# A change to a kernel

A Trainium2 kernel in Tile. Each change is traced through the code before it is run; then its result is given, and at the end why.

## The inputs

From the reference program:

~~~python
D_MODEL = 1024
BATCH = 1
SEQ = 1024
DEPTH = 1
SSM_D_INNER = D_MODEL
SSM_HEAD_DIM = 64
SSM_HEADS = SSM_D_INNER // SSM_HEAD_DIM
SSM_GROUPS = 4
SSM_D_STATE = 128
SSM_CONV = 4
SSM_CHUNK = 128
SSM_CONV_DIM = SSM_D_INNER + 2 * SSM_GROUPS * SSM_D_STATE
SB_HEAD_DIM = 128
SB_HEADS = 4
SB_QBLK = 128
NSA_HEAD_DIM = 64
NSA_Q_HEADS = 8
NSA_KV_HEADS = 2
CMP_STRIDE = 16
CMP_LEN = 2 * CMP_STRIDE
SEL_BLOCK = 64
N_SEL = 8
WINDOW = 512
NSA_QBLK = 32
D_FF = 11 * D_MODEL // 4
FFN_CONV = 3
NORM_EPS = 1e-6
NEG = -1e30
BIG = 1e30
IN_SPLIT_SIZES = (SSM_D_INNER, SSM_CONV_DIM, SSM_HEADS, 3 * SB_HEADS * SB_HEAD_DIM,
                  NSA_Q_HEADS * NSA_HEAD_DIM, 6 * NSA_KV_HEADS * NSA_HEAD_DIM, 3 * NSA_Q_HEADS, 3 * D_MODEL)
D_IN = sum(IN_SPLIT_SIZES)
kernel_name = "hybrid_ssd_stickbreak_nsa_block"
~~~

The reference program's inputs, by name, type and shape:

~~~text
x: float32 [1, 1024, 1024]
pre_mix_norm: float32 [1, 1024]
w_in: float32 [1, 1024, 9000]
ssm_conv_w: float32 [1, 4, 2048]
ssm_conv_b: float32 [1, 2048]
ssm_dt_bias: float32 [1, 16]
ssm_a_log: float32 [1, 16]
ssm_d: float32 [1, 16]
ssm_norm: float32 [1, 1024]
cmp_pos_k: float32 [1, 32, 64]
cmp_w1_k: float32 [1, 2048, 64]
cmp_w2_k: float32 [1, 64, 64]
cmp_pos_v: float32 [1, 32, 64]
cmp_w1_v: float32 [1, 2048, 64]
cmp_w2_v: float32 [1, 64, 64]
w_br_ssm: float32 [1, 1024, 1024]
w_br_sb: float32 [1, 512, 1024]
w_br_nsa: float32 [1, 512, 1024]
w_out: float32 [1, 1024, 1024]
post_mix_norm: float32 [1, 1024]
pre_ffn_norm: float32 [1, 1024]
ffn_w_up: float32 [1, 1024, 5632]
ffn_conv_w: float32 [1, 3, 5632]
ffn_conv_b: float32 [1, 5632]
ffn_w_down: float32 [1, 2816, 1024]
post_ffn_norm: float32 [1, 1024]
~~~

## The kernel

This version passes the check below. Parts that the changes do not touch are left out, as marked.

~~~python
import itertools
from contextlib import ExitStack, nullcontext
import numpy as np
import concourse.bass as bass
import concourse.tile as tile
from concourse import mybir
from concourse._compat import with_exitstack
F32 = mybir.dt.float32
R32 = mybir.dt.float32r
BF = mybir.dt.bfloat16
AF = mybir.ActivationFunctionType
OP = mybir.AluOpType
AX = mybir.AxisListType.X
PSUM = bass.MemoryType.PSUM
DRAM = bass.MemoryType.DRAM
# ... lines 16 to 22 left out
PV_PRE, PV_FFN, PV_SSM, PV_D, PV_CW, PV_CB, PV_FW, PV_FB, PV_PM, PV_PF = np.cumsum(
    [0, 8, 8, 8, 8, 64, 16, 132, 44, 8]).tolist()
PV_N = PV_PF + 8
C_TI, C_MD, C_ME, C_TS, C_NT, C_SM = [128 * i for i in range(6)]
C_N = 7 * 128
SWAP = 32, 127
def consts():
# ... lines 30 to 33 left out
    key[list(SWAP)] = SWAP[::-1]
# ... lines 35 to 63 left out
    bias = b.reshape(2, 4, 8, 128, 64).transpose(0, 2, 3, 1, 4).reshape(16, 128, 256)
# ... lines 65 to 69 left out
    add = np.where(valid, np.where(forced, f(1e30), f(0)), f(NEG)).astype(f)
    fa = np.stack([fac, add], 1).reshape(8, 128, 32).transpose(1, 0, 2).reshape(128, 256)
    some = (p >= 31).astype(f)[:, None]
    return dict(c_tab=tab, c_aug=aug, c_qa=qa.reshape(128, 192), c_bias=np.ascontiguousarray(bias),
                c_fa=np.ascontiguousarray(fa), c_some=some)
def layout(a):
# ... lines 76 to 85 left out
    x = g.pop("x")[0]
# ... lines 87 to 135 left out
DOWN = [(0, 2), (2, 4)]
LAST = [(0, 512), (512, 768), (768, 1024)]
START_GATES = 1
N_GATES = 12
SB_GATES = (12, 14, 16, 18, 22, 24)
SB_LATE = 24
NSA_FILL = (2, 0)
NSA_SLOTS = 9
NSA_LAG = 3
NSA_EARLY = 32
NSA_LEAD = 0
NSA_SWITCH = (10, 1)
# ... lines 148 to 156 stand in the diff
U0_BUFS = 6
U1_BUFS = 2
SNAPS = 6
OSQ = 6
ORDER7 = (1, 2, 6, 7, 5, 4, 3)
N_FIRST = 4
SB_SLO = 1
SB_WLO = 0
O_POOL = (0, 2)
# ... lines 166 to 169 left out
def trunk(ctx: ExitStack, tc: tile.TileContext, A: dict, outT: bass.AP, dbg=None):
    nc = tc.nc
    act = nc.scalar.activation
    V, P = nc.vector, nc.gpsimd
    in_order = [False]
    def pe(f):
        def g(*a, **k):
            i = f(*a, **k)
            return tc.keep_in_program_order(i) if in_order[0] else i
        return g
    mm, tr = pe(nc.tensor.matmul), pe(nc.tensor.transpose)
    def fl(ap):
        return ap.bitcast(F32)
    cp = ctx.enter_context(tc.tile_pool(name="const", reuse_waits="tile", bufs=1))
    dram = ctx.enter_context(tc.tile_pool(name="scratch", reuse_waits="tile", bufs=1, space=DRAM))
    wp = ctx.enter_context(tc.tile_pool(name="w", reuse_waits="tile", bufs=1))
# ... lines 186 to 188 left out
    tp = mixers.enter_context(tc.tile_pool(name="tables", side="right", reuse_waits="tile", bufs=1))
# ... lines 190 to 195 left out
    ident = cp.tile([128, 128], F32, name="ident")
    tri_i = tab[:, C_TI:C_TI + 128]
# ... lines 198 to 200 left out
    def rsqrt_mean(r, v, ps, n):
        act(r, ps, AF.Ln, scale=1.0 / n, bias=eps)
        V.tensor_scalar(v, ps, 1.0 / n, EPS, op0=OP.mult, op1=OP.add)
        act(r, r, AF.Exp, scale=-0.5)
        V.tensor_tensor(v, v, r, op=OP.mult)
        V.scalar_tensor_tensor(v, v, -0.5, r, op0=OP.mult, op1=OP.mult)
        return V.scalar_tensor_tensor(r, v, 1.5, r, op0=OP.add, op1=OP.mult)
    def sigmoid(dst, src):
        act(dst, src, AF.Exp, scale=-1.0)
        act(dst, dst, AF.Ln, bias=1.0)
        act(dst, dst, AF.Exp, scale=-1.0)
    def pvc(base, i, n=1):
        return pv[:, base + i:base + i + n]
    scr = {}
    def scratch(name, shape):
        scr[name] = dram.tile(shape, F32, name=name, tag=name)
        return scr[name]
    y_d = scratch("y_d", [16 * 128, T])
    g_d = scratch("g_d", [24 * 128, T])
    x1_d = scratch("x1_d", [DM, T])
    if dbg is not None:
        dbg.update(scr)
    def load_w(src, n, tiles=None, raw=None):
# ... lines 224 to 229 left out
        for c in range(0, n, w):
            s = slice(c, c + w)
            (V if tiles else P).tensor_tensor(lo[:, s], raw[:, s], fl(hi[:, s]), op=OP.subtract)
        return hi, lo
    def fm_unit(pool, w, rhs, nk, halves=(0, 1)):
        hi, lo = w
        out = []
        for h in halves:
            ps = pool.tile([128, 512], F32, name="dense", tag="dense")
            for k in range(nk):
                s = slice(k * 128, (k + 1) * 128)
                for a, b in ((hi, 0), (hi, 1), (lo, 0)):
                    mm(ps, a[:, s], rhs(k, h)[b], start=k == 0 and a is hi and b == 0, stop=k == nk - 1 and a is lo)
            out.append(ps)
        return out
    def half_unit(pool, w, rhs, nk, h, out):
        ps = pool.tile([128, 512], F32, name="dense", tag="dense")
        out.append(ps)
        hi, lo = w
        for k in range(nk):
            s = slice(k * 128, (k + 1) * 128)
            for a, b in ((hi, 0), (hi, 1), (lo, 0)):
                mm(ps, a[:, s], rhs(k, h)[b], start=k == 0 and a is hi and b == 0, stop=k == nk - 1 and a is lo)
            yield
    def hs(h):
        return slice(h * 512, (h + 1) * 512)
    def conv(o, h, ps, taps, bias, halo):
        n = len(taps) - 1
        act(o, ps, AF.Identity, bias=bias, scale=taps[0])
# ... lines 259 to 264 left out
    st1 = ctx.enter_context(ExitStack())
    hx = ExitStack()
    hp = hx.enter_context(tc.tile_pool(name="hT", reuse_waits="tile", bufs=1))
    h_hi = hp.tile([128, 8, T], R32, name="h_hi")
    h_lo = hp.tile([128, 8, T], R32, name="h_lo")
    psd = st1.enter_context(tc.tile_pool(name="psd", reuse_waits="tile", bufs=2, space=PSUM))
    psa = st1.enter_context(tc.tile_pool(name="psa", reuse_waits="tile", bufs=1, space=PSUM))
    def h_rhs(k, h):
        s = slice(h * 512, (h + 1) * 512)
# ... lines 274 to 281 left out
    def ps_o():
        return ps_("o")
    def ps_b(dt=F32):
        return ps_("b", dt)
    def ps_tb():
        return ps_("t", BF)
    early = ExitStack()
    xp = early.enter_context(tc.tile_pool(name="xt", side="right", reuse_waits="tile", bufs=1))
# ... lines 290 to 292 left out
    tmw = start.enter_context(tc.tile_pool(name="tm_w", side="right", reuse_waits="tile", bufs=1))
    n1 = ExitStack()
    n1p = n1.enter_context(tc.tile_pool(name="n1", side="right", reuse_waits="tile", bufs=1))
# ... lines 296 to 350 left out
    def ps_d():
        return psd.tile([128, 512], F32, name="dense", tag="dense")
    def norm(h, ss):
        ps = ps_d()
        for n in range(4):
            mm(ps[:, n:n + 1], ss[:, n * 128:(n + 1) * 128], ones[:, 0:1], start=True, stop=True)
        rt, rq = [n1p.tile([128, 4], F32, name=f"r{n}", bufs=2) for n in "tq"]
        factor.append(rsqrt_mean(rt, ps[:, 4:8], ps[:, 0:4], DM))
        V.tensor_scalar(rq, rt, 0.125, None, op0=OP.mult)
        rb = n1p.tile([128, 4, 128], F32, name="rb")
        act(rb, rt[:, :, None].to_broadcast([128, 4, 128]), AF.Copy)
        r = ps_b()
        for n in range(4):
            tr(r[:, n * 128:(n + 1) * 128], rb[:, n, :], ident)
        return rq, r
# ... lines 366 to 378 left out
        for n, ps in enumerate(itertools.chain(*pss)):
# ... lines 380 to 391 left out
    def unit_steps(u, evict):
        w = load_w(A["wfm"][u], 1024)
        for h in range(2):
            ps, = fm_unit(psd, w, h_rhs, 8, halves=(h,))
            evict(h, ps)
            yield
    def fine_steps(u, evict):
        w = load_w(A["wfm"][u], 1024)
        for h in range(2):
            out = []
            yield from half_unit(psd, w, h_rhs, 8, h, out)
            evict(h, out[0])
    class Fill:
        def __init__(self, *gens):
            self.g = itertools.chain(*gens)
        def take(self, n):
            for _ in itertools.islice(self.g, n):
                pass
# ... lines 410 to 413 left out
    def weights7(wx, src0, src1, n):
        raws = []
        for m, src in enumerate((src0, src1)):
# ... lines 417 to 419 left out
            raws.append(raw)
        a11, a12, a21, a22 = [r[:, s] for r in raws for s in (slice(0, n), slice(n, 2 * n))]
# ... lines 422 to 424 left out
        P.tensor_tensor(wlo, raws[0], fl(whi), op=OP.subtract)
# ... lines 426 to 428 left out
        u3, u1, u2, u4 = [x[:, s] for x in (f31, f24) for s in (slice(0, n), slice(n, 2 * n))]
        P.tensor_tensor(u1, a21, a22, op=OP.add)
        P.tensor_tensor(u2, u1, a11, op=OP.add)
        P.tensor_tensor(u4, u2, a12, op=OP.add)
        act(h24, f24, AF.Copy)
        P.tensor_tensor(l24, f24, fl(h24), op=OP.subtract)
        P.tensor_tensor(u3, a11, a21, op=OP.add)
        act(h31, f31, AF.Copy)
        P.tensor_tensor(l31, f31, fl(h31), op=OP.subtract)
        act(ahi, a22, AF.Copy)
        P.tensor_tensor(alo, a22, fl(ahi), op=OP.subtract)
        lo, up = slice(0, n), slice(n, 2 * n)
        return {1: (whi[:, lo], wlo[:, lo]), 2: (whi[:, up], wlo[:, up]), 3: (h24[:, up], l24[:, up]),
                4: (ahi, alo), 5: (h31[:, up], l31[:, up]), 6: (h24[:, lo], l24[:, lo]), 7: (h31[:, lo], l31[:, lo])}
    def product(ps, w, rhs, q, first):
        hi, lo = w[q]
        for k, b in enumerate(rhs[q]):
            s = slice(k * 128, (k + 1) * 128)
            for n, (x, y) in enumerate(((hi, b[0]), (hi, b[1]), (lo, b[0]))):
                mm(ps, x[:, s], y, start=first and k == 0 and n == 0, stop=k == len(rhs[q]) - 1 and n == 2,
                   skip_group_check=True)
# ... lines 450 to 454 left out
    gp = hx.enter_context(tc.tile_pool(name="gp", reuse_waits="tile", bufs=2))
    def gates(j0, j1, steps=unit_steps):
        for j in range(j0, j1):
            def evict(h, ps):
                e = gp.tile([128, 512], F32, name="gate_e")
                sigmoid(e, ps)
                nc.sync.dma_start(g_d[j * 128:(j + 1) * 128, hs(h)], e)
            yield from steps(U_GATE + j, evict)
    s_d = scratch("s_d", [24 * 128, T])
    def ssm_units():
        wx = early.enter_context(tc.tile_pool(name="wx0", side="right", reuse_waits="tile", bufs=2))
        ev = early.enter_context(tc.tile_pool(name="ev", side="right", reuse_waits="tile", bufs=2))
# ... lines 467 to 485 left out
        for q, m in itertools.product(range(4), (0, 2, 1)):
            u0 = 6 * q + 2 * m
            halos = [ev.tile([128, 4], F32, name="halo", bufs=4) for _ in range(2)]
            def evict(n, h, ps):
                o = ev.tile([128, 512], F32, name="o")
                if m < 2:
                    cu = q * 4 + 2 * m + n
                    conv(o, h, ps, [pvc(PV_CW, 4 * cu + 3 - d) for d in range(4)], pvc(PV_CB, cu), halos[n])
                act(o, o if m < 2 else ps, AF.Silu)
                nc.sync.dma_start(s_d[(u0 + n) * 128:(u0 + n + 1) * 128, hs(h)], o)
            w = weights7(wx, A["wfm"][U_SSM + u0], A["wfm"][U_SSM + u0 + 1], 512)
            x, y, z, v = ps_d(), ps_s(), ps_t(), (ps_o, ps_b)[m % 2]()
# ... lines 498 to 513 left out
            product(x, w, rhs, 3, False)
            evict(0, 1, x)
    ssm_units()
    tc.keep_in_program_order(nc.scalar.preload_act_table_set(TABLE))
    early.close()
    both = ExitStack()
    keep = both.enter_context(tc.tile_pool(name="keep", side="right", reuse_waits="tile", bufs=1))
    dte = keep.tile([128, 2, 8, 16], F32, name="dte")
    dta = keep.tile([128, 8, 16], F32, name="dta")
# ... lines 523 to 529 stand in the diff
    V.tensor_copy(mask_d, tab[:, C_MD:C_MD + 128])
    nsa = ExitStack()
    nsa_stage(nc, tc, nsa, locals())
    nsa.close()
    hd = both.enter_context(tc.tile_pool(name="sb_ssd", side="right", reuse_waits="tile", bufs=2))
    def row_t(dt=F32):
        return hd.tile([128, 512], dt, name="row", bufs=26)
    def ssm_rows(q, ns, row=row_t):
        for n in ns:
            r = []
            for h in range(2):
                r.append(row())
                nc.sync.dma_start(r[h], s_d[(6 * q + n) * 128:(6 * q + n + 1) * 128, hs(h)])
            ssm[q].append(r)
# ... lines 544 to 549 left out
    lop = st2.enter_context(tc.tile_pool(name="lo", reuse_waits="tile", bufs=1))
    third = both.enter_context(tc.tile_pool(name="third", side="right", reuse_waits="tile", bufs=2))
# ... lines 552 to 564 left out
def nsa_stage(nc, tc, es, env):
    E = L(env)
    A, act, V, P, mm, tr, fl = E.A, E.act, E.V, E.P, E.mm, E.tr, E.fl
    ident, ps_s, ps_t, ps_o, ps_b, ps_tb = E.ident, E.ps_s, E.ps_t, E.ps_o, E.ps_b, E.ps_tb
    kp = es.enter_context(tc.tile_pool(name="nsa_k", reuse_waits="tile", bufs=1))
# ... lines 570 to 584 left out
    mask_e = kp.tile([128, 128], BF, name="mask_e")
    V.tensor_copy(mask_e, E.tab[:, C_ME:C_ME + 128])
    start = ExitStack()
    tmw = start.enter_context(tc.tile_pool(name="tm_w2", side="right", reuse_waits="tile", bufs=1))
    early = ExitStack()
    wk = early.enter_context(tc.tile_pool(name="nsa_w", side="right", reuse_waits="tile", bufs=1))
    ks_ = ExitStack()
    kt = ks_.enter_context(tc.tile_pool(name="nsa_kt", side="right", reuse_waits="tile", bufs=1))
# ... lines 593 to 603 left out
    ck = ck_.enter_context(tc.tile_pool(name="cmp", reuse_waits="tile", bufs=1))
    pos = ck.tile([128, 2, 2, 8, 2], F32, name="pos")
    nc.sync.dma_start(pos.rearrange("p s b l q -> p (s b l q)"), A["pos"])
    half = [slice(0, 64), slice(64, 128)]
    for s in range(2):
# ... lines 609 to 614 left out
        def evict(h, ps):
            for b, g, q in itertools.product(range(2), range(2), range(2)):
                V.tensor_tensor(kk[b][half[q], :, g * 64 + h * 32:g * 64 + (h + 1) * 32],
                                ps[half[g]].rearrange("p (c l q) -> p q l c", l=8, q=2)[:, q],
                                pos[half[g], s, b, :, q, None].to_broadcast([64, 8, 32]), op=OP.add)
        for _ in E.unit_steps(E.U_CMP + s, evict):
            pass
        ph = ps_o()
# ... lines 623 to 625 left out
        e = ck.tile([128, 64], F32, name="ce", bufs=2)
        E.sigmoid(e[:127], ph[:127, :64])
        V.tensor_tensor(e[:127], ph[:127, :64], e[:127], op=OP.mult)
        pt = ps_b()
        tr(pt[:64, :127], e[:127], ident[:127, :127])
        ht = ck.tile([64, 2, 2, 64], F32, name="ht", bufs=2)
        V.memset(ht, 0.0)
        for d in range(2):
            V.tensor_copy(ht[:, :, d, 1:64], pt[:64, :128].rearrange("p (g n) -> p g n", g=2)[:, :, :63])
        pk = ps_b()
# ... lines 636 to 641 left out
        for g in range(2):
            dst = (KC if s == 0 else VC)[g]
            P.memset(dst, 0.0)
# ... lines 645 to 647 left out
    kg = es.enter_context(tc.tile_pool(name="nsa_kg", reuse_waits="tile", bufs=1))
# ... lines 649 to 651 left out
    kx = kx_.enter_context(tc.tile_pool(name="nsa_kx", reuse_waits="tile", bufs=1))
    k_d = [E.dram.tile([192, T], F32, name=f"k_d{a}", tag=f"k_d{a}") for a in range(2)]
# ... lines 654 to 683 left out
    fill = E.Fill(E.gates(START_GATES, N_GATES, E.fine_steps))
# ... lines 685 to 692 left out
    act(da, da, AF.Exp, scale=-1.0)
    act(da, da, AF.Ln, bias=1.0)
# ... lines 695 to 701 left out
    wk = es.enter_context(tc.tile_pool(name="nsa_q", reuse_waits="tile", bufs=2))
# ... lines 703 to 705 left out
    def compressed(g, i):
# ... lines 707 to 717 left out
        ps = pq[:, 256:]
        for a in range(2):
            mm(ps[:, a * 128:(a + 1) * 128], qT[:, a, :], KC[g], start=True, stop=True)
        bias = wk.tile([128, 256], F32, name="cbias")
# ... lines 722 to 724 left out
        V.tensor_tensor(ps, ps, bias, op=OP.add)
# ... lines 726 to 754 left out
        pt = ps_b()
# ... lines 756 to 760 left out
        po = pt[:, 256:]
# ... lines 762 to 782 left out
    def maxima(g, i):
# ... lines 784 to 787 left out
        for h in range(4):
            for a in range(2):
# ... lines 790 to 792 left out
                for n, (c0, c1) in enumerate(parts):
# ... lines 794 to 796 left out
                    last = c1 == hi
# ... lines 798 to 804 left out
                    yield
        pz = ps_t()
        p3 = pz[:, :256].bitcast(BF)
        m = pz[:, 256:264].rearrange("p (h a) -> p h a", a=2)
        V.tensor_reduce(m, mx, axis=AX, op=OP.max)
# ... lines 810 to 813 left out
        for _ in range(MM_LAG):
            yield
        for h in range(4):
            tr(p3[96:128, h * 128:(h + 1) * 128], MM[:, h, :], ident_b)
        V.tensor_copy(Q1[96:128, :], p3[96:128])
    def attend():
        run = []
        def score(g, i, a, kb):
            Q1, Q2, _ = res[g, i]
            pz = ps_s()
            ks = slice(kb * 128, (kb + 1) * 128)
# ... lines 825 to 827 left out
            act(w.rearrange("p h q -> p (h q)"), pz, AF.Exp)
            if kb == i:
                P.affine_select(w, w, pattern=[[0, 4], [1, 128]], compare_op=OP.is_ge, fill=0.0, base=0,
                                channel_multiplier=-1)
            elif a == 1 and kb == i - 4:
                P.affine_select(w, w, pattern=[[0, 4], [-1, 128]], compare_op=OP.is_ge, fill=0.0, base=-1,
# ... lines 834 to 838 left out
            P.tensor_tensor(lo, wf, fl(hi), op=OP.subtract)
            return hi, lo
        def value(w, g, i, a, kb):
            k0 = max(0, i - 4) if a else 0
            if kb == k0:
                po[0] = ps_o()
            hi, lo = w
            mm(po[0][:65], V_hi[:, kb, a, g], hi, start=kb == k0, stop=False)
            mm(po[0][:65], V_lo[:, kb, a, g], hi, start=False, stop=False)
            mm(po[0][:65], V_hi[:, kb, a, g], lo, start=False, stop=kb == i)
            if kb == i:
                oT = wk.tile([128, 512], F32, name="oT", bufs=2)
                act(oT[:65], po[0][:65], AF.Copy)
                later.append((1, lambda: merge(oT, g, i, a)))
        def merge(oT, g, i, a):
            y = res[g, i][2]
            pb = ps_s()
            pbv = pb[:, :4 * 66].rearrange("p (h d) -> p h d", h=4)
            for h in range(4):
                tr(pbv[:, h, 0:65], oT[:65, h * 128:(h + 1) * 128], ident[:65, :65])
# ... lines 859 to 861 left out
            V.tensor_tensor(pbv[:, :, 0:64], pbv[:, :, 0:64], f[:, :, None].to_broadcast([128, 4, 64]), op=OP.mult)
            V.tensor_tensor(y, y, pbv[:, :, 0:64], op=OP.add)
            if a == 1:
                later.append((2, lambda: finish(g, i, y)))
        def finish(g, i, y):
            pt = ps_s()
            yf = y.rearrange("p h d -> p (h d)")
            for a in range(2):
                tr(pt[:, a * 128:(a + 1) * 128], yf[:, a * 128:(a + 1) * 128], ident)
            yT = wk.tile([128, 2, 128], F32, name="yT", bufs=1)
            act(yT.rearrange("p a b -> p (a b)"), pt[:, :256], AF.Copy)
            r0 = (12 + 2 * g) * 128
            nc.sync.dma_start(E.y_d[r0:r0 + 256, i * 128:(i + 1) * 128].rearrange("(a p) q -> p a q", p=128), yT)
        po, later, wait = [None], [], []
        while True:
            b = yield
            now = [f for n, f in later if n == 0]
            later[:] = [(n - 1, f) for n, f in later if n > 0]
            wait.append(b and (score(*b), *b))
            for f in now:
                f()
            b = yield
            if len(wait) > NSA_LAG:
                b = wait.pop(0)
# ... lines 886 to 889 left out
    E.in_order[0] = True
    att = attend()
    next(att)
    for n in range(-2, 17):
# ... lines 894 to 904 left out
        blocks = [None] * lead + [next(it) if (m + 1) * nb // cnt > m * nb // cnt else None for m in range(cnt)]
# ... lines 906 to 908 left out
        for m, b in enumerate(blocks):
# ... lines 910 to 914 left out
            idle = next(ga, 0) == 0
            ready = n != 7 or m >= NSA_SWITCH[0]
            if ready:
                idle = next(gb, 0) == 0 and idle
            fill.take(NSA_FILL[0] if b is None else NSA_FILL[1] + idle)
            next(att)
            if ready:
                next(gb, 0)
        for _ in itertools.chain(ga, gb):
            pass
    df = E.dta.rearrange("p c h -> p (c h)")
    ps = ps_b()
    for n, lhs in enumerate((E.tri_i, E.ones, E.tab[:, C_TS:C_TS + 128])):
        mm(ps[:, n * 128:(n + 1) * 128], lhs, df, start=True, stop=True)
    fc = "p c h -> p (c h)"
    act(E.acu.rearrange(fc), ps[:, :128], AF.Copy)
    act(E.eac.rearrange(fc), ps[:, :128], AF.Exp)
    act(E.eend.rearrange(fc), ps[:, 128:256], AF.Exp)
    te = E.dte[:, 1].rearrange(fc)
    act(te, ps[:, 256:384], AF.Exp)
    V.tensor_tensor(te, te, E.dte[:, 0].rearrange(fc), op=OP.mult)
# ... lines 936 to 942 stand in the diff
    E = L(env)
# ... lines 944 to 950 stand in the diff
        def ev_q(c, ps):
            act(q_hi[c], ps, AF.Copy, scale=SB_SCALE)
            V.scalar_tensor_tensor(q_lo[c], ps, SB_SCALE, fl(q_hi[c]), op0=OP.mult, op1=OP.subtract)
        def ev_k(c, ps):
            act(k_hi[c], ps, AF.Copy)
            V.tensor_tensor(k_lo[c], ps, fl(k_hi[c]), op=OP.subtract)
            hi, lo, src = [x.rearrange("p (t k) -> p t k", k=128) for x in (k_hi[c], k_lo[c], ps)]
            for m, n in (SWAP, SWAP[::-1]):
                act(hi[:, :, m], src[:, :, n], AF.Copy)
                V.tensor_tensor(lo[:, :, m], src[:, :, n], fl(hi[:, :, m]), op=OP.subtract)
        def ev_v(c, ps):
# ... lines 962 to 964 left out
            for m, n in (SWAP, SWAP[::-1]):
                act(vs[:, :, m], src[:, :, n], AF.Copy)
            pt = E.psd.tile([128, 512], F32, name="dense", tag="dense")
            for j in range(4):
                s = slice(j * 128, (j + 1) * 128)
                tr(pt[:, s], vT[:, s], ident)
            act(v_hi[c], pt, AF.Copy)
            V.tensor_tensor(v_lo[c], pt, fl(v_hi[c]), op=OP.subtract)
        for n, ev in enumerate((ev_q, ev_k, ev_v)):
# ... lines 974 to 980 stand in the diff
        def cols(kb):
            j = kb - 4 * c
            return j, min(max(j, 0) * 128, 256), slice(kb % 4 * 128, (kb % 4 + 1) * 128)
        def strict(x, kb):
            j, c0, _ = cols(kb)
            if j >= 0:
                dg = slice(c0, (j + 1) * 128)
                V.tensor_tensor(x[:, dg], x[:, dg], E.sb_mask[:, 256 - (dg.stop - c0):], op=OP.min)
        def score(kb):
# ... lines 990 to 997 left out
            act(a[:, c0:], a[:, c0:], AF.Exp)
            act(a[:, c0:], a[:, c0:], AF.Ln, bias=1.0)
# ... lines 1000 to 1003 left out
            st[kb] = pz, a, z
        def carry(kb):
            _, c0, _ = cols(kb)
            pz, a, _ = st[kb]
            if kb < top:
                b0 = cols(kb + 1)[1]
                row = a[SWAP[0]:SWAP[0] + 1, b0:]
                V.tensor_tensor(row, row, st[kb + 1][0][0:1, b0:], op=OP.subtract)
            s_hi = tl("s_hi", R32)
            s_lo = tl("s_lo", R32)
            act(s_hi[:, c0:], a[:, c0:], AF.Copy)
            (P if SB_SLO else V).tensor_tensor(s_lo[:, c0:], a[:, c0:], fl(s_hi[:, c0:]), op=OP.subtract)
            mm(pz[:, c0:], E.neg_tri_r, s_hi[:, c0:], start=True, stop=False)
            mm(pz[:, c0:], E.neg_tri_r, s_lo[:, c0:], start=False, stop=True)
        def value(kb):
            _, c0, ks = cols(kb)
            pz, _, z = st[kb]
            V.tensor_tensor(z[:, c0:], z[:, c0:], pz[:, c0:], op=OP.add)
            act(z[:, c0:], z[:, c0:], AF.Exp)
            strict(z, kb)
            w_hi = tl("w_hi", R32)
            w_lo = tl("w_lo", R32)
            act(w_hi[:, c0:], z[:, c0:], AF.Copy)
            (P if SB_WLO else V).tensor_tensor(w_lo[:, c0:], z[:, c0:], fl(w_hi[:, c0:]), op=OP.subtract)
            for n, (l, r) in enumerate(((v_hi, w_hi), (v_lo, w_hi), (v_hi, w_lo))):
                last[0] = mm(po[:, c0:], l[kb // 4][:, ks], r[:, c0:], start=kb == top and n == 0, stop=kb == 0 and n == 2,
                   skip_group_check=True)
        for n in range(top + 3):
            for f, m in ((carry, n - 1), (value, n - 2), (score, n)):
# ... lines 1033 to 1039 stand in the diff
        gens = [chain(h, 1, ps_s, ps_o, *qkv), chain(h, 0, ps_t, ps_b, *qkv)]
        n = m = i = 0
        while gens:
            for x in list(gens):
                if len(gens) == 2 and x is gens[1] and n % 2:
                    continue
                if next(x, 0) == 0:
                    gens.remove(x)
                m += SB_FILL[h]
                fill.take(int(m))
                m -= int(m)
                i += 1
                if late and i > SB_LATE:
                    with tc.issue_after(last[0].ins):
                        late.take(2)
            n += 1
    last = [None]
    st = [[] for _ in range(4)]
    E.Fill(project(0, st[0])).rest()
    cut = SB_GATES
    for h in range(4):
        more = [project(h + 1, st[h + 1])] if h < 3 else []
        if h == 3:
            E.ssm_rows(0, range(6))
        fill = E.Fill(*more, E.gates(cut[h], cut[h + 1], E.fine_steps))
        late = E.Fill(E.gates(cut[4], cut[5], E.fine_steps)) if h == 3 else None
        attend(h, fill, late, *st[h])
        fill.rest()
    with tc.issue_after(last[0].ins):
        late.rest()
def ssd_stage(nc, tc, es, env):
    E = L(env)
    A, act, V, P, mm, tr, fl = E.A, E.act, E.V, E.P, E.mm, E.tr, E.fl
# ... lines 1073 to 1143 stand in the diff
            r = wk.tile([128, 4], F32, name="r")
# ... lines 1145 to 1172 stand in the diff
            hi, lo = [yb.tile([128, T], R32, name=f"y{n}{k}") for n in ("hi", "lo")]
            nc.sync.dma_start(fl(lo), E.y_d[(k0 + k) * 128:(k0 + k + 1) * 128, :])
            act(hi, fl(lo), AF.Copy)
            V.tensor_tensor(lo, fl(lo), fl(hi), op=OP.subtract)
            out.append([(hi[:, E.hs(h)], lo[:, E.hs(h)]) for h in range(2)])
        return out
    class Bank:
        def tile(self, *a, **k):
            return ps_s()
    def branch(br, k0, src, ys):
        ys = ys or rows(k0)
        ahead = [E.load_w(A[src][0], 512)]
        for j in range(8):
            w = ahead.pop()
            if j < 7:
                ahead.append(E.load_w(A[src][j + 1], 512))
            for h in range(2):
                e = E.row_t()
                nc.sync.dma_start(e, E.g_d[(br * 8 + j) * 128:(br * 8 + j + 1) * 128, E.hs(h)])
                out = []
                yield from E.half_unit(Bank(), w, lambda k, h: ys[k][h], 4, h, out)
                if br == 2:
                    d = E.part[h, j] = E.lo_t(F32)
                    V.tensor_tensor(d, out[0], e, op=OP.mult)
                else:
                    V.tensor_tensor(e, out[0], e, op=OP.mult)
                    P.tensor_tensor(E.part[h, j], E.part[h, j], e, op=OP.add)
    held = E.ssm
    gens = [None] * 4
    E.ssm_rows(1, range(4), E.third_t)
# ... lines 1203 to 1222 stand in the diff
    A, act, V, P, mm, tr, fl, pvc = E.A, E.act, E.V, E.P, E.mm, E.tr, E.fl, E.pvc
    load_w, fm_unit = E.load_w, E.fm_unit
    mp = es.enter_context(tc.tile_pool(name="hi", reuse_waits="tile", bufs=1))
    def hi_t(dt=R32):
        return mp.tile([128, 512], dt, name="hi", bufs=16)
    lo_t = E.lo_t
    mix, h2 = {}, {}
    hs = E.hs
    br = ExitStack()
    bt = br.enter_context(tc.tile_pool(name="br", reuse_waits="tile", bufs=2))
    E.st1.close()
    psd = es.enter_context(tc.tile_pool(name="psd2", reuse_waits="tile", bufs=6, space=PSUM))
    psn = es.enter_context(tc.tile_pool(name="psn", reuse_waits="tile", bufs=2, space=PSUM))
    for j0 in range(0, 8, 2):
        two = []
        for j in (j0, j0 + 1):
# ... lines 1239 to 1241 left out
            two.append((j, w, e))
        for h in range(2):
            for j, w, e in two:
                ps, = fm_unit(psd, w, lambda k, h: E.ys[k, h], 8, halves=(h,))
                b = e[:, hs(h)]
                V.tensor_tensor(b, ps, b, op=OP.mult)
                P.tensor_tensor(b, E.part[h, j], b, op=OP.add)
# ... lines 1249 to 1254 left out
    up_ = es.enter_context(tc.tile_pool(name="up", side="right", reuse_waits="tile", bufs=U_BUFS))
    op2 = es.enter_context(tc.tile_pool(name="o", reuse_waits="tile", bufs=1))
# ... lines 1257 to 1259 left out
    ow = op.enter_context(tc.tile_pool(name="ow", reuse_waits="tile", bufs=2))
    rows, w_o = [], {}
    for h in range(2):
        o = [x_t(F32) for _ in range(8)]
        rows.append(o)
        def sumsq(sums, src, eng=V):
            sq = ow.tile([128, 512], F32, name="osq", bufs=OSQ)
            act(sq, src, AF.Square)
            if sums[0] is None:
                sums[0] = sq
            else:
                eng.tensor_tensor(sums[0], sums[0], sq, op=OP.add)
        def sum_up(sqs, n):
            mm(sums[0], E.ones, sqs[n], start=n == 0, stop=n == 7, skip_group_check=True)
        def rstd(*sums):
            ps = psn.tile([128, 512], F32, name="psn", tag="psn")
            for n, (ss,) in enumerate(sums):
                mm(ps, E.ones, ss, start=n == 0, stop=n == len(sums) - 1)
            return factor(ps, ss)
        def factor(ps, ss):
            V.tensor_scalar(ss, ps, 1.0 / DM, EPS, op0=OP.mult, op1=OP.add)
            act(ps, ps, AF.Ln, scale=1.0 / DM, bias=E.eps)
            act(ps, ps, AF.Exp, scale=-0.5)
# ... lines 1283 to 1294 left out
        ss, st = [None], [None]
        sums, sqs = [], []
        if h == 1:
            sums.append(psn.tile([128, 512], F32, name="psn", tag="psn"))
        for j in range(8):
            x = ow.tile([128, 512], F32, name="ox", bufs=8)
            nc.sync.dma_start(x, A["xT"][j * 128:(j + 1) * 128, hs(h)])
            V.scalar_tensor_tensor(o[j], o[j], pvc(PV_PM, j), r, op0=OP.mult, op1=OP.mult)
            e = P if j in O_POOL else V
            e.tensor_tensor(o[j], o[j], x, op=OP.add)
            if h == 0:
                sumsq(st if j in O_POOL else ss, o[j], e)
            else:
                sq = ow.tile([128, 512], F32, name="osq", bufs=OSQ)
                act(sq, o[j], AF.Square)
                sqs.append(sq)
                sum_up(sqs, j)
            nc.sync.dma_start(E.x1_d[j * 128:(j + 1) * 128, hs(h)], o[j])
        r = rstd(ss, st) if h == 0 else factor(sums[0], ow.tile([128, 512], F32, name="osq", bufs=OSQ))
        for j in range(9):
            if j < 8:
                i = V.scalar_tensor_tensor(o[j], o[j], pvc(PV_FFN, j), r, op0=OP.mult, op1=OP.mult)
# ... lines 1317 to 1319 left out
            if j > 0:
                hi, lo = h2[h, j - 1]
                if j - 1 in H_POOL:
                    P.tensor_tensor(lo, o[j - 1], fl(hi), op=OP.subtract)
# ... lines 1324 to 1327 left out
    wx = wx_.enter_context(tc.tile_pool(name="wx", reuse_waits="tile", bufs=2))
    fw = es.enter_context(tc.tile_pool(name="ffn", side="right", reuse_waits="tile", bufs=1))
    def bank():
# ... lines 1331 to 1335 left out
    m_d = E.scratch("m_d", [NFF * 128, T])
    m7_d = E.scratch("m7_d", [4 * len(DOWN7) // 2 * 7 * 128, 512])
    def conv(u, h, ps, st):
        s = u % 2
        if h == 0:
            st["halo", s] = halos[:, 4 * (u % 16):4 * (u % 16) + 4]
        st[s, h] = up_.tile([128, 512], F32, name=f"u{s}", bufs=(U0_BUFS, U1_BUFS)[s])
        E.conv(st[s, h], h, ps, [pvc(PV_FW, 3 * u + 2 - d) for d in range(3)], pvc(PV_FB, u), st["halo", s])
        if s == 0:
            act(ps, st[0, h], AF.Gelu_apprx_tanh)
            st["gelu", h] = ps
# ... lines 1347 to 1369 left out
    later = []
    def combine(p, b11, b12, b21, b22):
# ... lines 1372 to 1377 left out
        def two():
# ... lines 1379 to 1394 left out
    def up_pair(f, rhs, between=None):
        st = {}
# ... lines 1397 to 1402 left out
        V.tensor_tensor(y, y, s1, op=OP.add)
# ... lines 1404 to 1410 left out
        V.tensor_tensor(s2, z, s2, op=OP.subtract)
# ... lines 1412 to 1414 left out
        V.tensor_tensor(v, v, s2, op=OP.add)
        conv(2 * f + 1, 0, v, st)
        V.tensor_tensor(z, z, s3, op=OP.subtract)
# ... lines 1418 to 1457 left out
        V.tensor_tensor(lo, whole, fl(hi), op=OP.subtract)
# ... lines 1459 to 1473 left out
    def down7(c, sets, w0=None):
        def product2(ps, q, n, first):
            hi, lo = w[q]
            for k in range(2):
                s = slice((2 * n + k) * 128, (2 * n + k + 1) * 128)
                b = sets[k][q]
                for m, (x, y) in enumerate(((hi, b[0]), (hi, b[1]), (lo, b[0]))):
                    mm(ps, x[:, s], y, start=first and k == 0 and m == 0, stop=k == 1 and m == 2,
                       skip_group_check=True)
# ... lines 1483 to 1526 left out
    last = len(DOWN) - 1
    f0, nf = DOWN[last]
    ms = [[None, None] for _ in range(nf)]
    ws = []
    def w_split(j, place):
        ws.append(load_w(A[f"wdn{last}"][j], 512, place, up_.tile([128, 512], F32, name="snap", bufs=SNAPS)))
    for k in range(nf):
        ms[k][0] = m_split(f0 + k, 0)
# ... lines 1535 to 1537 left out
        ms[k][1] = m_split(f0 + k, 1)
# ... lines 1539 to 1541 left out
    x1p = es.enter_context(tc.tile_pool(name="x1", reuse_waits="tile", bufs=1))
# ... lines 1543 to 1547 left out
    def norm_rows(ss, W):
        n = W // 128
        ps, r = [psn.tile([128, 512], F32, name="psn", tag="psn") for _ in range(2)]
# ... lines 1551 to 1554 left out
        rb = up_.tile([128, 512], F32, name="u1", bufs=U1_BUFS)
# ... lines 1556 to 1560 left out
        ps = ps[:, :W]
        v = up_.tile([128, 512], F32, name="u1", bufs=U1_BUFS)[:, :W]
        act(v, ps, AF.Identity, scale=1.0 / DM, bias=E.eps)
        act(ps, ps, AF.Ln, scale=1.0 / DM, bias=E.eps)
        act(ps, ps, AF.Exp, scale=-0.5)
        V.tensor_tensor(v, v, ps, op=OP.mult)
        V.scalar_tensor_tensor(v, v, -0.5, ps, op0=OP.mult, op1=OP.mult)
        V.scalar_tensor_tensor(ps, v, 1.5, ps, op0=OP.add, op1=OP.mult)
        return ps
    def start_norm(h, s, ss, norm):
        W = s.stop - s.start
# ... lines 1572 to 1578 left out
    for s0, s1 in LAST:
        h = s0 // 512
        s = slice(s0 - h * 512, s1 - h * 512)
        W = s1 - s0
# ... lines 1583 to 1617 left out
def kernel(**inputs):
# ... lines 1619 to 1623 left out
    A = {k: nc.dram_tensor("in_" + k, v.shape, mybir.dt.from_np(v.dtype), kind="ExternalInput").ap()
# ... lines 1625 to 1630 left out
~~~

## The check

Each version is built for the chip and then run in the instruction-level simulator with its race detector on. The run must end, and the outputs must be finite and agree with the reference within bounds. A version can fail by a data race, a semaphore race, a deadlock, NaN or inf, wrong values, a read of memory that it has not written, or a refusal by the build. The simulator fills memory that was never written with NaN and refuses most reads of bytes that still belong to an earlier tile. Tile gives a tile its slot at its first write; tiles of one tag take their slots in the order in which the code first writes them, while other ready work may be reordered; a deadlock over slots is found when the kernel is built.

## Change 1, to the kernel above

~~~diff
--- before.py
+++ after.py
@@ -148,9 +148,9 @@
 MM_LAG = 3
 SB_FILL = (2.2, 2.2, 2.2, 2)
 SSD_AT = (0, 1, 8, 9)
-SSD_LEAD = 2
-SSD_FILL = 3
-DEC_BUFS = 4
+SSD_FROM = 2
+SSD_FILL = 2, 1, 1
+SSD_LATE = 0, 0
 X_BUFS = 36
 W_BUFS = (3, 4, 4)
 U_BUFS = 4
@@ -523,7 +523,10 @@
     acu = keep.tile([128, 8, 16], F32, name="acu")
     eac = keep.tile([128, 8, 16], F32, name="eac")
     eend = keep.tile([128, 8, 16], F32, name="eend")
-    ac_d = scratch("ac_d", [8, 16, 128])
+    ac_d = dram.tile([3, 8, 16, 128], BF, name="ac_d", tag="ac_d")
+    sel = keep.tile([24, 8], BF, name="sel")
+    V.tensor_tensor(sel, ident[0:24, 0:8], ident[0:24, 8:16], op=OP.add)
+    V.tensor_tensor(sel, sel, ident[0:24, 16:24], op=OP.add)
     ident_b = keep.tile([128, 128], BF, name="ident_b")
     V.tensor_copy(ident_b, ident)
     mask_d = keep.tile([128, 128], BF, name="mask_d")
@@ -936,7 +939,12 @@
     tr(ps[:, 384:512], E.acu.rearrange(fc), ident)
     ac = wk.tile([128, 128], F32, name="ac", bufs=1)
     act(ac, ps[:, 384:512], AF.Copy, scale=-1.0)
-    nc.sync.dma_start(E.ac_d.rearrange("c h t -> (c h) t"), ac)
+    for n in range(3):
+        b = wk.tile([128, 128], BF, name="ab", bufs=3)
+        act(b, ac, AF.Copy)
+        nc.sync.dma_start(E.ac_d[n].rearrange("c h t -> (c h) t"), b)
+        if n < 2:
+            V.tensor_tensor(ac, ac, b, op=OP.subtract)
     E.in_order[0] = False
     fill.rest()
 def sb_stage(nc, tc, es, env):
@@ -944,7 +952,7 @@
     A, act, V, P, mm, tr, fl = E.A, E.act, E.V, E.P, E.mm, E.tr, E.fl
     ident, ps_s, ps_t, ps_o, ps_b = E.ident, E.ps_s, E.ps_t, E.ps_o, E.ps_b
     row_t = E.row_t
-    wk = es.enter_context(tc.tile_pool(name="sb_w", reuse_waits="tile", bufs=2))
+    wks = [es.enter_context(tc.tile_pool(name=f"sb_w{c}", reuse_waits="tile", bufs=2)) for c in range(2)]
     def project(h, res):
         res.extend([row_t(R32) for _ in range(2)] for _ in range(6))
         q_hi, q_lo, k_hi, k_lo, v_hi, v_lo = res
@@ -974,7 +982,7 @@
             yield from E.fine_steps(E.U_SB + 3 * h + n, ev)
     def chain(h, c, ps_z, ps_out, q_hi, q_lo, k_hi, k_lo, v_hi, v_lo):
         def tl(nm, dt=F32, bufs=None):
-            return wk.tile([128, 512], dt, name=nm, tag=f"{nm}{c}", bufs=bufs)
+            return wks[c].tile([128, 512], dt, name=nm, bufs=bufs)
         po = ps_out()
         top = 4 * c + 3
         st = {}
@@ -1033,7 +1041,7 @@
                 if 0 <= m <= top:
                     f(top - m)
                     yield
-        y = wk.tile([128, 512], F32, name="ysb", bufs=2)
+        y = wks[1].tile([128, 512], F32, name="ysb", bufs=2)
         act(y, po, AF.Copy)
         nc.sync.dma_start(E.y_d[(8 + h) * 128:(9 + h) * 128, c * 512:(c + 1) * 512], y)
     def attend(h, fill, late, *qkv):
@@ -1073,71 +1081,71 @@
     ident, ps_s, ps_t, ps_o, ps_b, pvc = E.ident, E.ps_s, E.ps_t, E.ps_o, E.ps_b, E.pvc
     wk = es.enter_context(tc.tile_pool(name="ssd_w", reuse_waits="tile", bufs=2))
     yb = es.enter_context(tc.tile_pool(name="ssd_y", reuse_waits="tile", bufs=1))
-    marks = []
     def scan(q, x0, x1, B, C):
         xs = x0, x1
         state = wk.tile([128, 4, 64], F32, name="state")
-        bank_b, bank_o = (E.ps_d, E.ps_d) if q % 2 else (ps_b, ps_o)
         sf = state.rearrange("p h d -> p (h d)")
         hs = slice(4 * q, 4 * q + 4)
-        def decay(c):
-            d = wk.tile([128, 4, 128], F32, name="dec", bufs=DEC_BUFS)
-            nc.sync.dma_start(d, E.ac_d[c:c + 1, hs, :].to_broadcast([128, 4, 128]))
-            return d
+        ac = wk.tile([24, 512], BF, name="ac")
+        nc.sync.dma_start(ac, E.ac_d[:, :, hs, :].rearrange("a c h t -> (a c) (h t)"))
         def front(c):
             h, cs = c // 4, slice(c % 4 * 128, (c % 4 + 1) * 128)
-            dec = ahead.pop(0)
+            pseg = E.ps_d()
+            mm(pseg, E.sel[:, c:c + 1].to_broadcast([24, 128]), ac, start=True, stop=True)
+            dec = wk.tile([128, 4, 128], F32, name="dec", bufs=3)
+            for n in range(4):
+                act(dec[:, n], pseg[:, n * 128:(n + 1) * 128], AF.Relu, scale=-1.0,
+                    bias=E.acu[:, c, 4 * q + n:4 * q + n + 1])
+            df = dec.rearrange("p h t -> p (h t)")
+            act(df, df, AF.Exp, scale=-1.0)
+            ce = None
+            if c > 0:
+                ce = wk.tile([128, 4, 128], F32, name="ce", bufs=3)
+                act(ce.rearrange("p h t -> p (h t)"), pseg, AF.Exp)
+                P.tensor_tensor(ce, ce, C[h][:, None, cs].to_broadcast([128, 4, 128]), op=OP.mult)
             pt = ps_t()
             for n in range(2):
                 tr(pt[:, n * 128:(n + 1) * 128], xs[n][h][:, cs], ident)
             tr(pt[:, 256:384], B[h][:, cs], ident)
             mm(pt[:, 384:512], B[h][:, cs], C[h][:, cs], start=True, stop=True)
-            for n in range(4):
-                act(dec[:, n], dec[:, n], AF.Relu, bias=E.acu[:, c, 4 * q + n:4 * q + n + 1])
-            df = dec.rearrange("p h t -> p (h t)")
-            act(df, df, AF.Exp, scale=-1.0)
-            xd = wk.tile([128, 2, 4, 64], F32, name="xd", bufs=4)
+            Bc = wk.tile([128, 2, 128], F32, name="Bc", bufs=3)
+            V.tensor_tensor(Bc[:, 1], pt[:, 384:512], E.tri_i, op=OP.mult)
+            act(Bc[:, 0], pt[:, 256:384], AF.Copy)
+            xd = wk.tile([128, 2, 4, 64], F32, name="xd", bufs=3)
             V.tensor_tensor(xd, pt[:, None, :256].rearrange("p a (h d) -> p a h d", h=4).to_broadcast([128, 2, 4, 64]),
                             E.dte[:, :, c, hs, None].to_broadcast([128, 2, 4, 64]), op=OP.mult)
-            Bc = wk.tile([128, 2, 128], F32, name="Bc", bufs=4)
-            V.tensor_tensor(Bc[:, 1], pt[:, 384:512], E.tri_i, op=OP.mult)
-            act(Bc[:, 0], pt[:, 256:384], AF.Copy)
-            P.tensor_tensor(dec, dec, Bc[:, 1:2, :].to_broadcast([128, 4, 128]), op=OP.mult)
-            return c, h, cs, xd, dec, Bc
-        def back(c, h, cs, xd, W, Bc):
-            pb = bank_b()
+            V.tensor_tensor(dec, dec, Bc[:, 1:2, :].to_broadcast([128, 4, 128]), op=OP.mult)
+            return c, h, cs, xd, dec, ce, Bc
+        def carry(c, h, cs, xd, W, ce, Bc):
+            bank = (ps_o if q % 2 else ps_b)()
+            po = [bank[(n % 2) * 64:(n % 2 + 1) * 64, (n // 2) * 128:(n // 2 + 1) * 128] for n in range(4)]
             if c > 0:
-                mm(pb[:, :256], C[h][:, cs], sf, start=True, stop=True)
-                yi = wk.tile([128, 4, 64], F32, name="yi")
-                V.tensor_tensor(yi, pb[:, :256].rearrange("p (h d) -> p h d", h=4),
-                                E.eac[:, c, hs, None].to_broadcast([128, 4, 64]), op=OP.mult)
+                for n in range(4):
+                    mm(po[n], state[:, n, :], ce[:, n, :], start=n < 2, stop=False, skip_group_check=True)
             if c < 7:
-                pst = pb[:, 256:512]
-                mm(pst, Bc[:, 0, :], xd[:, 1].rearrange("p h d -> p (h d)"), start=True, stop=True)
+                pst = bank[:, 256:512]
+                mm(pst, Bc[:, 0, :], xd[:, 1].rearrange("p h d -> p (h d)"), start=c == 0, stop=True,
+                   skip_group_check=True)
                 if c == 0:
                     V.tensor_copy(sf, pst)
                 else:
                     P.tensor_tensor(state, state, E.eend[:, c, hs, None].to_broadcast([128, 4, 64]), op=OP.mult)
                     V.tensor_tensor(sf, sf, pst, op=OP.add)
-            po = bank_o()
+            return bank, po
+        def back(bank, po, c, h, cs, xd, W, ce, Bc):
             for n in range(4):
-                o = po[(n % 2) * 64:(n % 2 + 1) * 64, (n // 2) * 128:(n // 2 + 1) * 128]
-                last = mm(o, xd[:, 0, n, :], W[:, n, :], start=n < 2, stop=c == 0, skip_group_check=True)
-            if c > 0:
-                yf = yi.rearrange("p h d -> p (h d)")
-                for n in range(2):
-                    ns = slice(n * 128, (n + 1) * 128)
-                    last = mm(po[:, ns], yf[:, ns], ident, start=False, stop=True, skip_group_check=True)
-            marks.append(last)
+                mm(po[n], xd[:, 0, n, :], W[:, n, :], start=False, stop=True, skip_group_check=True)
             for n in range(2):
                 x = xs[n][h][:, cs]
-                V.scalar_tensor_tensor(x, x, pvc(PV_D, 2 * q + n), po[:, n * 128:(n + 1) * 128],
+                V.scalar_tensor_tensor(x, x, pvc(PV_D, 2 * q + n), bank[:, n * 128:(n + 1) * 128],
                                        op0=OP.mult, op1=OP.add)
         def norm(h):
             zs = [z[h] for z in held[q][4:]]
             for n, z in enumerate(zs):
                 P.tensor_tensor(xs[n][h], xs[n][h], z, op=OP.mult)
                 act(z, xs[n][h], AF.Square)
+            later.append([SSD_LATE[0], sums, h, zs])
+        def sums(h, zs):
             ps = ps_t()
             for m, n in itertools.product(range(4), range(2)):
                 mm(ps[:, m:m + 1], zs[n][:, m * 128:(m + 1) * 128], E.ones[:, 0:1], start=n == 0, stop=n == 1)
@@ -1145,28 +1153,44 @@
             E.rsqrt_mean(r, ps[:, 4:8], ps[:, 0:4], 256)
             rb = zs[0]
             act(rb.rearrange("p (n t) -> p n t", t=128), r[:, :, None].to_broadcast([128, 4, 128]), AF.Copy)
+            later.append([SSD_LATE[1], out, h, zs, ps])
+        def out(h, zs, ps):
             for m in range(4):
                 ms = slice(m * 128, (m + 1) * 128)
-                tr(ps[:, ms], rb[:, ms], ident)
+                tr(ps[:, ms], zs[0][:, ms], ident)
             for n, z in enumerate(zs):
                 V.scalar_tensor_tensor(z, xs[n][h], pvc(PV_SSM, 2 * q + n), ps, op0=OP.mult, op1=OP.mult)
                 hi, lo = [(E.third_t if q % 2 else E.row_t)(R32) for _ in range(2)]
                 act(hi, z, AF.Copy)
                 V.tensor_tensor(lo, z, fl(hi), op=OP.subtract)
                 E.ys[2 * q + n, h] = hi, lo
-        ahead = [decay(0), decay(1)]
+            if h == 1 and q < 2:
+                E.ssm_rows(q + 2, (4, 5))
+        later = []
         st = front(0)
         yield
         for c in range(8):
             new = front(c + 1) if c < 7 else None
-            back(*st)
-            if c < 6:
-                ahead.append(decay(c + 2))
-            if c == 4:
-                norm(0)
+            yield
+            two = carry(*st)
+            yield
+            back(*two, *st)
+            if c % 4 == 3:
+                norm(c // 4)
             yield
             st = new
-        norm(1)
+            for x in list(later):
+                x[0] -= 1
+                if x[0] < 0:
+                    later.remove(x)
+                    x[1](*x[2:])
+        while later:
+            yield
+            for x in list(later):
+                x[0] -= 1
+                if x[0] < 0:
+                    later.remove(x)
+                    x[1](*x[2:])
     def rows(k0):
         out = []
         for k in range(4):
@@ -1203,20 +1227,25 @@
     y_nsa = rows(12)
     E.ssm_rows(1, (4, 5))
     fill = E.Fill(branch(2, 12, "wb_nsa", y_nsa), branch(1, 8, "wb_sb", None))
-    for n in range(SSD_AT[-1] + 12):
+    E.in_order[0] = True
+    n = 0
+    while n == 0 or any(gens):
         if n == 6:
             E.ssm_rows(2, range(4))
         if n == 7:
             E.ssm_rows(3, range(4), E.third_t)
         for q, at in enumerate(SSD_AT):
-            if n >= at:
-                if n == at:
-                    gens[q] = scan(q, *held[q][:4])
-                if next(gens[q], 0) == 0 and q < 2 and len(held[q + 2]) < 6:
-                    E.ssm_rows(q + 2, (4, 5))
-                if n < at + 9:
-                    with tc.issue_after(marks[-SSD_LEAD].ins) if len(marks) >= SSD_LEAD else nullcontext():
-                        fill.take(SSD_FILL)
+            if n == at:
+                gens[q] = scan(q, *held[q][:4])
+            if gens[q]:
+                for m in range(3 if n > at else 1):
+                    if next(gens[q], 0) == 0:
+                        gens[q] = None
+                        break
+                    if n >= SSD_FROM:
+                        fill.take(SSD_FILL[m])
+        n += 1
+    E.in_order[0] = False
     fill.rest()
 def tail_stage(nc, tc, es, env):
     E = L(env)
~~~

### Trace

1. The diff, in order.
- Constants: `SSD_LEAD`, `SSD_FILL = 3` and `DEC_BUFS` go; `SSD_FROM`, `SSD_FILL = 2, 1, 1` and `SSD_LATE` come.
- Setup: `ac_d` becomes DRAM BF `[3, 8, 16, 128]`; `sel` `[24, 8]` BF is new in `keep`.
- End of `nsa_stage`: three BF parts of `ac` are stored, with the residue subtracted between them.
- `sb_stage`: pool `sb_w` splits into `sb_w0` and `sb_w1`; `ysb` sits in `wks[1]`.
- `scan`: `decay` goes. `ac` `[24, 512]`, `pseg` (psd), `dec` (3 slots), `ce`, `carry`, a new `back`, and `norm` cut into `norm`/`sums`/`out` come.
- Driver: three steps per generator per trip, PE in program order, `issue_after(marks...)` gone.

2. Constants. Every removed name (`SSD_LEAD`, `DEC_BUFS`, `marks`) loses its uses in the same diff. `SSD_FILL[m]` is indexed with m in 0..2, and its length is 3. Closed.

3. `sel`. Is it written before use, and is it right? `ident[0:24, 0:8]` has ones at (c, c), columns 8:16 at (8+c, c), columns 16:24 at (16+c, c). Both inputs start at partition 0. After the two adds, column c has ones at rows c, 8+c and 16+c. The values 0 and 1 are exact in BF. All entries are +1, so the selector carries no sign. Closed.

4. Stores of `ac_d`. `b` is a BF copy of `ac`, goes to `E.ac_d[n]`, and for n = 0, 1 `ac` becomes the remainder. Three slots of `ab` serve three trips. The parts sum to `ac` to about 24 bits. Row c*16+h of `b` lands at `[n, c, h, :]`. Closed as to layout; the sign of `ac` is taken up in step 8.

5. Load in `scan`. `E.ac_d[:, :, hs, :]` as `(a c) (h t)`: a steps 16384 elements and c steps 2048, eight c per a, so they merge; h steps 128 with 128 t, so 512 elements run contiguously. Row a*8+c matches `sel`. All three parts are written in `nsa_stage` before this read, through a tile that Tile tracks. Closed.

6. `sb_stage`. Tags change from `{nm}{c}` in one pool to `nm` in a pool per c. `ysb` keeps two slots of its own tag in `wks[1]`. The tile counts per chain stay the same. Closed.

7. PSUM groups in `carry`/`back`. Is any sum cleared half-way? The four `po` blocks: n=0 on partitions 0-63, columns 0-127; n=1 on 64-127, the same columns; n=2 and 3 on columns 128-255.
- Chunk 0: `pst` with `start=c == 0` clears the bits of the whole bank on all quadrants. `back` then writes columns 0-255 with `start=False` onto clear bits, which overwrites, as the Trainium skill's PSUM page states.
- Chunk 3: n=0 clears quadrants 0-1 and n=1 quadrants 2-3; n=2, 3 and `pst` write clear bits; `back` adds to all four.
- Chunk 7: no `pst`; the rest is the same.
PE runs in program order here, so the clears come first. The single bank of q is left by `back`'s reads before the next `carry`. Even q uses `ps_b` and odd q `ps_o`. Closed.

8. Signs in `front`. What does `pseg` hold, and do its readers expect that? The context line stays: `act(ac, ps[:, 384:512], AF.Copy, scale=-1.0)`, where those columns are the transpose of `E.acu`. So `ac` is -acu(t), and the parts sum to -acu(t). With the positive selector, `pseg[:, h*128+t]` = -acu(t) on every partition.

The removed code loaded the same -acu(t) and did `act(dec, dec, AF.Relu, bias=acu)`: relu(acu(s) - acu(t)), then Exp with scale -1, giving exp(acu(t) - acu(s)) for t ≥ s. That is the decay.

The new line has `AF.Relu, scale=-1.0, bias=E.acu[...]` on `pseg`: relu(acu(t) + acu(s)). `eac` is Exp of the same sums that `acu` copies, and decays require acu ≤ 0. Example: acu(s) = -1, acu(t) = -3. Old: relu(2), then exp(-2) = 0.135. New: relu(-4) = 0, then exp(0) = 1. So `dec` is 1 everywhere and the intra-chunk decay is lost. This is certain on every schedule.

9. `ce`, for c > 0: `act(ce, pseg, AF.Exp)` gives exp(-acu(t)). The removed code multiplied C·state by `E.eac` = exp(acu(t)). The factor is therefore inverted: growth in place of decay. Does it stay finite? fp32 exp overflows when -acu exceeds about 88.7, and acu is a running sum over 128 tokens, so a mean step of 0.7 in any one of 16 heads suffices. The input values that fix dt and A are left out. The code gives a hint: the passing version spends a Relu pass before Exp, where a bias in the Exp itself would have saved a pass. For t < s the unclamped argument is acu(t) - acu(s), as large as -acu; the result would be multiplied by a zero of `tri_i`, which only inf would spoil. The clamp makes sense if exp(-acu) overflows. Then `ce` holds inf, times C of either sign ±inf, and the matmul over 128 states mixes them to NaN, which passes through `x` and `norm` into `ys`.

10. Other operands of `front` and `carry`. `P.tensor_tensor(ce, ce, C...)` reads SBUF only; the Trainium skill's GPSIMD page bars PSUM there. `dec` times `Bc[:, 1:2]` comes after the `Bc` write. `ce` is None only at c = 0, where `carry` skips it. `state` is copied at c = 0 before its first read at c = 1. Closed.

11. `ps_t` held from `sums` to `out`. For q = 0, `sums` runs at trip 5 and `out` at trip 6. Between them come `front(5)` of q 0 and `front(4)` of q 1, each taking a "t" tile, with PE in order. With one slot of that tag, those transposes would wait for a release behind them on PE; with two they use the other. The slot count stands in the omitted lines, so no finding rests on it.

12. Driver. Generators start at n = 0, 1, 8, 9; q = 2 needs six held tiles, four at n = 6 and (4, 5) from `out` of q = 0 with h == 1, which runs before q = 2's `norm`. The loop ends when all are None, and n = 9 comes while q = 2 runs. Closed.

13. Weighing. The sign of `pseg` is wrong on every schedule, in both of its readers. With small |acu| the outputs would be finite and wrong; with the range that the clamp suggests, `Exp` on `pseg` overflows first and NaN follows. The slot count of "t" remains an open but lesser risk. The forecast is a failure by inf or NaN, with finite wrong values as the nearest alternative.

Verdict before the run: it produces NaN or inf (chance of passing: 3 in 100).

### Result

The version produced NaN or inf.

~~~text
NonfiniteError: dt.float32@dense_13091_set:[[512, 128], [1, 512]]_acted has 3584 nonfinite elements, 5.46875%
~~~

## Trying a fix

Steps 8 and 9 found it. The message's dense tile fits `pseg`: its rows are equal, and 3584 nonfinite elements are 28 of 512 columns times 128 partitions. `Exp` overflowed there on -acu. Storing +acu mends both readers at their common source, the `ac` copy.

~~~diff
--- before.py
+++ after.py
@@ -939,5 +939,5 @@
     tr(ps[:, 384:512], E.acu.rearrange(fc), ident)
     ac = wk.tile([128, 128], F32, name="ac", bufs=1)
-    act(ac, ps[:, 384:512], AF.Copy, scale=-1.0)
+    act(ac, ps[:, 384:512], AF.Copy)
     for n in range(3):
         b = wk.tile([128, 128], BF, name="ab", bufs=3)
~~~

`pseg` becomes acu(t). The Relu then yields relu(acu(s) - acu(t)), the removed code's argument, and `ce` carries exp(acu(t)), the factor that `eac` gave. No tile, wait or bank use changes, and the build already passed. What remains is a second fault that the early stop hid, such as a race in the later chunks or a wrong sum in the shared bank; recounting the groups showed none. Chance of passing: 90 in 100.

The patched version passed the check.

The run confirms that the sign was the fault: with `ac` stored as +acu, both readers of `pseg` get the sum they expect, and the check passes; the patched version was not run on a chip. The patch cures it and gives up no overlap and no part of the change. The code shows another place: the `scale` of the Relu and of the Exp on `pseg`. The forecast's count of the bank's groups was tested only as part of this whole run.

## Why change 1 failed

The rule is out = func(scale·in + bias), from the Trainium skill's ScalarE page; the sign comes from the code. Before the change the same negated sums were read by a Relu without a scale, and the factor on C·state came from `eac`, so `scale=-1.0` at the store was right. The Relu's error alone would give no inf or NaN, because `dec` is a finite 1; only the comparison with the reference could show it. A chip would be harmed too, by the ScalarE formula: wrong decays and overflow, not run.

The trace in hindsight. Steps 8 and 9 decided it: step 8 fixed `pseg` as "-acu(t) on every partition", and step 9 named the Exp with the inverted factor. The message settles step 9's open range: the Exp does overflow. Step 9's guess from the clamp ("The clamp makes sense if exp(-acu) overflows") rested on inputs that are left out and proved consistent with the result; its later path through ±inf products to NaN was not reached. Step 11's slot count of "t" rests on left-out lines; the patched version keeps that code and passed.

To carry over. When a stored operand is already negated and a change moves its reader to new activation calls, write the sign of the stored value beside each call's `scale` and `bias` and test one number through both.
